# A change to a kernel

A Trainium2 kernel in Tile. Each change is traced through the code before it is run; then its result is given, and at the end why.

## The inputs

From the reference program:

~~~python
D_MODEL = 1024
BATCH = 1
SEQ = 256
DEPTH = 1
D_MIX = D_MODEL
D_ATT = D_MIX // 2
ATT_HEAD_DIM = 64
ATT_HEADS = D_ATT // ATT_HEAD_DIM
D_MLSTM = D_MIX - D_ATT
MLSTM_HEADS = 4
MLSTM_HEAD_DIM = D_MLSTM // MLSTM_HEADS
IN_WIDTH = 3 * D_ATT + 4 * D_MLSTM + 2 * MLSTM_HEADS
MOBA_BLOCK = 256
MOBA_TOPK = 3
MOBA_Q_CHUNK = 32
ROPE_THETA = 10000.0
MLSTM_CHUNK = 128
CONV_WIDTH = 4
N_GROUPS = 4
EXPERTS_PER_GROUP = 8
N_EXPERTS = N_GROUPS * EXPERTS_PER_GROUP
TOP_K_EXPERTS = 2
D_EXPERT = 512
MOE_BLOCK_ROWS = 256
NORM_EPS = 1e-6
NEG_INF = -1e30
DEPTH_2 = 2
N_MIXERS = 2
GRID_W = 64
Q_BLOCK = 128
EPS = 1e-6
A_HEAD_DIM = 64
A_N_HEADS = D_MODEL // (2 * A_HEAD_DIM)
A_ROT = A_HEAD_DIM // 4
ROPE_THETA_1D = 500000.0
B_HEAD_DIM = 128
B_N_HEADS = D_MODEL // B_HEAD_DIM
B_N_KV = max(1, B_N_HEADS // 4)
B_GROUP = B_N_HEADS // B_N_KV
ROPE_THETA_AXIAL = 10000.0
D_FF = -(-8 * D_MODEL // (3 * 256)) * 256
N_A_LAYERS = (DEPTH_2 + 1) // 2
N_B_LAYERS = DEPTH_2 // 2
def setup_inputs(seed=0):
    out = dict(first_inputs(seed))
    for name, value in second_inputs(seed + 1).items():
        if name != "x":
            out[name + "_2"] = value
    return out
def setup_inputs(seed=0):
    import zlib
    import numpy as np
    out = dict(_drawn_inputs(seed))
    spreads = {}
    factors = {'norm1_g': 8.0,
     'conv_b': 8.0,
     'attn_out_g': 8.0,
     'mlstm_out_g': 8.0,
     'norm2_g': 5.324,
     'b_rg': 8.0,
     'b_re': 8.0,
     'norm_f_g': 2.743,
     'ada_b_2': 3.591,
     'norm1_g_2': 8.0,
     'norm2_g_2': 7.206,
     'a_lam_k1_2': 4.352,
     'a_lam_q2_2': 64.0,
     'a_lam_k2_2': 200.0,
     'a_subln_g_2': 8.0,
     'b_qnorm_g_2': 8.0,
     'b_knorm_g_2': 8.0,
     'final_g_2': 7.179}
    for name, (base, spread) in spreads.items():
        noise = np.random.default_rng([zlib.crc32(name.encode()), seed]).standard_normal(out[name].shape)
        drawn = base * np.exp(spread * noise) if base else spread * noise
        out[name] = jnp.asarray(drawn.astype(out[name].dtype))
    for name, factor in factors.items():
        out[name] = (out[name] * factor).astype(out[name].dtype)
    return out
~~~

## The kernel

This version passes the check below. Parts that the changes do not touch are left out, as marked.

~~~python
import math
from contextlib import ExitStack
import numpy as np
import concourse.bass as bass
import concourse.tile as tile
from concourse import mybir
from concourse._compat import with_exitstack
F32 = mybir.dt.float32
F32R = mybir.dt.float32r
BF = mybir.dt.bfloat16
I32 = mybir.dt.int32
U32 = mybir.dt.uint32
AF = mybir.ActivationFunctionType
OP = mybir.AluOpType
AX = mybir.AxisListType
T, D = 256, 1024
TT, DC = T // 128, D // 128
EPS = 1e-6
NEG = -1e30
NE, CAP, FE = 32, 32, 512
FF = 2816
UNIT = 4096
RING = 4
AHEAD = 1
RING2, RINGC = 4, 1
OVERFLOW_AT = 4
FIN = ((0, 6), (6, 11))
FOUT = ((0, 3), (3, 6))
C_ID, C_IOTA, C_IOTAE, C_N = 0, 128, 160, 192
A_ONEH, A_FREQ, A_N = 0, 512, 544
X_CA, X_SA, X_CX, X_SX, X_N = 0, 16, 32, 160, 288
B_ID, B_TRI, B_MASK, B_MASKT, B_ONE, B_N = 0, 128, 256, 384, 512, 640
def constants():
    f = np.float32
    p = np.arange(128)[:, None]
    j = np.arange(128)[None, :]
    c = np.zeros((128, C_N), f)
    c[:, C_ID:C_ID + 128] = p == j
    c[:, C_IOTA:C_IOTA + 32] = np.arange(1, 33)
    c[:, C_IOTAE:C_IOTAE + 32] = np.arange(32)
    a = np.zeros((128, A_N), f)
    for h in range(4):
        a[h, A_ONEH + h * 128:A_ONEH + (h + 1) * 128] = 1
    a[:, A_FREQ:A_FREQ + 32] = f(10000.0) ** (-np.arange(32, dtype=f) / f(32))
    x = np.zeros((128, X_N), f)
    t = np.arange(T)
    fa = f(500000.0) ** (-np.arange(8, dtype=f) / f(8))
    ang = (t.astype(f)[:, None] * fa[None, :]).astype(f)
    x[:, X_CA:X_CA + 16] = np.cos(ang).reshape(2, 128, 8).transpose(1, 0, 2).reshape(128, 16)
    x[:, X_SA:X_SA + 16] = np.sin(ang).reshape(2, 128, 8).transpose(1, 0, 2).reshape(128, 16)
    fx = f(10000.0) ** (-np.arange(32, dtype=f) / f(32))
    ar = ((t // 64).astype(f)[:, None] * fx[None, :]).astype(f)
    ac = ((t % 64).astype(f)[:, None] * fx[None, :]).astype(f)
    an = np.stack([ar, ac], 1)
    x[:, X_CX:X_CX + 128] = np.cos(an).reshape(2, 128, 64).transpose(1, 0, 2).reshape(128, 128)
    x[:, X_SX:X_SX + 128] = np.sin(an).reshape(2, 128, 64).transpose(1, 0, 2).reshape(128, 128)
    m = np.zeros((128, B_N), f)
    m[:, B_ID:B_ID + 128] = p == j
    m[:, B_TRI:B_TRI + 128] = p < j
    m[:, B_MASK:B_MASK + 128] = np.where(j > p, f(NEG), f(0))
    m[:, B_MASKT:B_MASKT + 128] = np.where(p > j, f(NEG), f(0))
    m[:, B_ONE:B_ONE + 128] = 1
    return c, a, x, m
def lay_out(i):
    a = {k: np.asarray(v) for k, v in i.items()}
    f = np.float32
    cc = np.ascontiguousarray
    def cols(w):
        n = w.shape[1] // 512
        return cc(w.reshape(DC, 128, n, 512).transpose(2, 1, 0, 3)).reshape(n, 128, UNIT)
    def rows(w):
        k = w.shape[0] // 128
        w = w.reshape(k, 128, D).transpose(1, 0, 2)
        return cc(w).reshape(128, k * D)
    quads = ((0, 1), (3, 4), (2, 5))
    def ada(w):
        w = w.reshape(DC, 128, 6, 2, 512)
        q = np.stack([w[:, :, list(v)] for v in quads])
        q = q.reshape(3, 4, 2, 128, 4, 512).transpose(0, 1, 3, 2, 4, 5)
        return cc(q).reshape(3, 4, 128, UNIT)
    def pc(v):
        return v.reshape(-1, 128).T
    def mcol(b, n1, n2):
        b = b.reshape(6, D)
        return np.concatenate([pc(b[0]), pc(b[1]), pc(n1), pc(b[3]), pc(b[4]), pc(n2)], 1)
    o = {}
    o["x"] = cc(a["x"].reshape(T, D))
    o["cond"] = cc(np.stack([a["c"].reshape(DC, 128).T, a["c_2"].reshape(DC, 128).T], 1)).reshape(128, 2 * DC)
    o["pos"] = cc(a["positions"].reshape(TT, 128).T)
    o["const"], o["const_a"], o["const_x"], o["const_b"] = constants()
    o["ada"] = np.stack([ada(a["w_ada"][0]), ada(a["ada_w_2"][0]), ada(a["ada_w_2"][1])])
    mods = ((a["b_ada"][0], a["norm1_g"][0], a["norm2_g"][0]),
            (a["ada_b_2"][0], a["norm1_g_2"][0], a["norm2_g_2"][0]),
            (a["ada_b_2"][1], a["norm1_g_2"][1], a["norm2_g_2"][1]))
    o["mcol"] = cc(np.concatenate([mcol(*m) for m in mods], 1))
    o["brow"] = np.stack([m[0].reshape(6, 2, 512)[[2, 5]].reshape(4, 512) for m in mods])
    w = a["w_in"][0]
    o["w_in"] = cols(cc(w[:, 0:3584]))
    wg = np.zeros((D, 64), f)
    wg[:, 0:4] = w[:, 3584:3588]
    wg[:, 32:36] = w[:, 3588:3592]
    o["w_gate"] = cc(wg.reshape(DC, 128, 64).transpose(1, 0, 2)).reshape(128, DC * 64)
    o["b_gate"] = cc(a["b_gate"].reshape(2, 4).T)
    cw = np.concatenate([a["conv_w"][0], a["conv_b"]], 0)
    o["conv"] = cc(cw.reshape(5, DC, 128).transpose(2, 1, 0)).reshape(128, DC * 5)
    o["og"] = cc(np.concatenate([pc(a["attn_out_g"]), pc(a["mlstm_out_g"])], 1))
    o["w_out"] = rows(a["w_out"][0])
    wr = np.concatenate([a["w_rg"][0], a["w_re"][0]], 1)
    o["w_r"] = cc(wr.reshape(DC, 128, 36).transpose(1, 0, 2)).reshape(128, DC * 36)
    o["b_r"] = cc(np.concatenate([a["b_rg"], a["b_re"]], 1))
    def up(w):
        w = w.reshape(8, 4, 4, 2, 128, FE).transpose(0, 2, 4, 3, 1, 5)
        return cc(w).reshape(8, 4, 128, UNIT)
    o["w1"] = up(a["w1"][0])
    o["w3"] = up(a["w3"][0])
    o["w2"] = cc(a["w2"][0].reshape(8, 4, 4, 128, D).transpose(0, 2, 3, 1, 4)).reshape(8, 4, 128, UNIT)
    o["gf"] = np.stack([a["norm_f_g"], a["final_g_2"]])
    w = a["a_w_qkv_2"][0]
    qk = [w[:, z * D + p * 256:z * D + (p + 1) * 256] for p in range(4) for z in range(2)]
    v = [w[:, 2 * D + n * 512:2 * D + (n + 1) * 512] for n in range(2)]
    o["aqkv"] = cols(cc(np.concatenate(qk[0:2] + v[0:1] + qk[2:6] + v[1:2] + qk[6:8], 1)))
    o["awo"] = rows(a["a_w_o_2"][0])
    o["lam"] = cc(np.concatenate([a["a_lam_q1_2"], a["a_lam_k1_2"], a["a_lam_q2_2"], a["a_lam_k2_2"]], 1))
    o["sub_g"] = cc(a["a_subln_g_2"].T)
    o["qk_g"] = cc(np.concatenate([a["b_qnorm_g_2"], a["b_knorm_g_2"]], 1))
    w = a["b_w_qkv_2"][0]
    o["bqkv"] = cols(cc(np.concatenate([w[:, 1024:1536], w[:, 0:1024]], 1)))
    o["bwo"] = rows(a["b_w_o_2"][0])
    w = a["f_w_in_2"].reshape(2, D, 2, 22, 128).transpose(0, 1, 3, 2, 4)
    o["fin"] = np.stack([cols(cc(w[l]).reshape(D, 2 * FF)) for l in range(2)])
    o["fout"] = np.stack([rows(a["f_w_out_2"][l]) for l in range(2)])
    return o
@with_exitstack
def block_pair_kernel(ctx: ExitStack, tc: tile.TileContext, d, out, stop=None):
    nc = tc.nc
    ve, se, po, te, sy = nc.vector, nc.scalar, nc.gpsimd, nc.tensor, nc.sync
    cnt = [0]
    def mk(pool, shape, dt, tag, **kw):
        cnt[0] += 1
        return pool.tile(shape, dt, tag=tag, name=f"{tag}_{cnt[0]}", **kw)
    def new_pool(name, side="left"):
        st = ExitStack()
        return st.enter_context(tc.tile_pool(name=name, bufs=1, side=side, reuse_waits="tile")), st
    heap = {}
    def tk_(k, shape, dt):
        pool, n = heap[k]
        return mk(pool, shape, dt, f"k{k}", bufs=n)
    def t1(shape, dt=F32):
        return tk_(1, shape, dt)
    def t2(shape, dt=F32):
        return tk_(2, shape, dt)
    def t4(shape, dt=F32):
        return tk_(4, shape, dt)
    base = ctx.enter_context(tc.tile_pool(name="base", bufs=1))
    sm = ctx.enter_context(tc.tile_pool(name="sm", bufs=26))
    ring = ctx.enter_context(tc.tile_pool(name="ring", bufs=RING, side="right"))
    pp = ctx.enter_context(tc.tile_pool(name="ps", bufs=4, space=bass.MemoryType.PSUM))
    def psum():
        return mk(pp, [128, 512], F32, "b")
    def psum_g():
        return mk(pp, [128, 512], F32, "g")
    def small(n, dt=F32):
        assert n <= 32
        return mk(sm, [128, 32], dt, "s")[:, :n]
    units = []
    def plan(name, aps):
        units.extend((name, ap) for ap in aps)
    def ada_units(l, q):
        return [(f"ada{l}.{q}", d["ada"][l, q, u]) for u in range(4)]
    def plan_ada(l, q):
        units.extend(ada_units(l, q))
    def plan_rows(name, ap, k):
        plan(name, [ap[:, n * UNIT:min(k * D, (n + 1) * UNIT)] for n in range((k + 3) // 4)])
    def plan_ffn(l):
        for f in range(2):
            plan(f"fin{l}", [d["fin"][l, n] for n in range(*FIN[f])])
            plan(f"fout{l}", [d["fout"][l, :, n * UNIT:min(22 * D, (n + 1) * UNIT)] for n in range(*FOUT[f])])
    plan_ada(0, 0)
    ada2 = [u for q in (2, 1) for u in ada_units(0, q)]
    for n in range(7):
        plan("w_in", [d["w_in"][n]])
        units.append(ada2.pop(0))
    units.extend(ada2)
    plan_rows("w_out", d["w_out"], 8)
    for g in range(8):
        for k in ("w1", "w3", "w2"):
            plan(f"{k}.{g}", [d[k][g, u] for u in range(4)])
    second = len(units)
    plan_ada(1, 0)
    ada2 = [u for q in (2, 1) for u in ada_units(1, q)]
    for n in range(6):
        plan("aqkv", [d["aqkv"][n]])
        units.append(ada2.pop(0))
    units.extend(ada2)
    plan_rows("awo", d["awo"], 8)
    plan_ada(2, 0)
    plan_ffn(0)
    plan_ada(2, 1)
    ada2 = ada_units(2, 2)
    for n in range(3):
        plan("bqkv", [d["bqkv"][n]])
        units.append(ada2.pop(0))
    units.extend(ada2)
    plan_rows("bwo", d["bwo"], 8)
    plan_ffn(1)
    loaded, pos = [], [0]
    slots = {"pools": [(ring, RING)], "since": 0, "until": second}
    def set_slots(pools, until):
        slots.update(pools=pools, since=len(loaded), until=until)
    def prefetch(n):
        while len(loaded) < min(n, len(units)):
            i = len(loaded)
            name, ap = units[i]
            pool, nb = slots["pools"][0]
            if i < slots["until"]:
                k = (i - slots["since"]) % sum(n for _, n in slots["pools"])
                for pool, nb in slots["pools"][::-1]:
                    if k < nb:
                        break
                    k -= nb
            w = mk(pool, [128, UNIT], F32, "w", bufs=nb)
            sy.dma_start(w[:, :ap.shape[-1]], ap)
            loaded.append((name, w))
    def take(name):
        prefetch(pos[0] + sum(n for _, n in slots["pools"]))
        got, w = loaded[pos[0]]
        assert got == name, (got, name)
        loaded[pos[0]] = None
        pos[0] += 1
        return w
    def bcast(src, offset, n):
        return bass.AP(tensor=src.tensor, offset=src.offset + offset, ap=[[0, 128], [1, n]])
# ... lines 233 to 264 left out
    RS = -1.0 / 8192
    def rsqrt1(v):
        h = small(1, I32)
        ve.tensor_scalar(h, v.bitcast(I32), 1, None, op0=OP.logical_shift_right)
        y = small(1)
        ve.tensor_scalar(y.bitcast(I32), h, -1.0, float(0x5F3759DF), op0=OP.mult, op1=OP.add)
        for three in (3.0, 12.0, 768.0):
            a = small(1)
            ve.tensor_scalar(a, y, y, v, op0=OP.mult, op1=OP.mult)
            y2 = small(1)
            ve.scalar_tensor_tensor(y2, a, -three, y, op0=OP.add, op1=OP.mult)
            y = y2
        return y
    def mean_eps(ss, n, width):
        v = small(n)
        ve.tensor_scalar(v, ss, 1.0 / width, EPS, op0=OP.mult, op1=OP.add)
        return v
    def emit(steps):
        for _ in steps:
            pass
    def weave(*flows):
        live = [[0, n, steps] for steps, n in flows]
        while live:
            f = min(live, key=lambda f: (f[0] + 0.5) / f[1])
            f[0] += 1
            if next(f[2], live) is live:
                live.remove(f)
    def attention(n, ready, score, value, norm, turn, turn_ready=lambda: True):
        held, late = [], []
        def values():
            p, i, e = held.pop(0)
            value(p, i, e)
            if i == n - 1:
                late.append((p, norm(p)))
        for p in range(4):
            while not ready(p):
                yield
            for i in range(n):
                held.append((p, i, score(p, i)))
                if len(held) > AHEAD:
                    values()
                if late and i >= n // 2 and turn_ready():
                    turn(*late.pop(0))
                yield
# ... lines 309 to 315 left out
    def ada(l, q, ps):
        for u in range(4):
            w = take(f"ada{l}.{q}").rearrange("p (a j n) -> p a j n", a=2, j=4)
            for a in range(2):
                k = 2 * u + a
                for j in range(4):
                    te.matmul(ps[32 * j:32 * j + 32, :], scb[min(l, 1)][:, k, :], w[:, a, j, :],
                              start=k == 0, stop=k == DC - 1)
            yield
    def shift_scale(l, q, col, ps):
        yield from ada(l, q, ps)
        m = t2([128, 512])
        se.copy(m, ps)
        p2 = psum().rearrange("p (c n) -> p c n", c=4)
        for c in range(4):
            te.transpose(p2[:, c, :], m[:, c * 128:(c + 1) * 128], ident)
        ve.tensor_add(col.rearrange("p (j c) -> p j c", j=4), p2[:, :, 0:128:32].rearrange("p c j -> p j c"),
                      mcol[:, l, q, 0:16].rearrange("p (j c) -> p j c", j=4))
        ve.scalar_tensor_tensor(col[:, 8:16], col[:, 8:16], 1.0, mcol[:, l, q, 16:24], op0=OP.add, op1=OP.mult)
    def new_col(q):
        return mk(base, [128, 16], F32, f"col{q}")
    def gates(l, m, ps):
        po.memset(m, 0.0)
        po.dma_start(m[0:128:32, :], d["brow"][l])
        yield from ada(l, 2, ps)
        ve.tensor_add(m, ps, m)
    def spread(m, *gs):
        for j in range(4):
            po.partition_broadcast(gs[j // 2][:, j % 2 * 512:(j % 2 + 1) * 512], m[32 * j:32 * j + 1, :])
    parts = [None, 5]
    def split(w):
        wh = mk(parts[0], [128, 512], F32R, "wh", bufs=parts[1])
        wl = mk(parts[0], [128, 512], F32R, "wl", bufs=parts[1])
        se.copy(wh, w)
        ve.tensor_sub(wl, w, wh.bitcast(F32))
        return wh, wl
    def mm3(ps, ah, al, bh, bl, first, last):
        te.matmul(ps, ah, bh, start=first, stop=False, skip_group_check=True)
        te.matmul(ps, ah, bl, start=False, stop=False, skip_group_check=True)
        te.matmul(ps, al, bh, start=False, stop=last, skip_group_check=True)
    def halves(tag="", pool=None):
        return tuple([mk(pool or parts[0], [128, T], F32R, f"{tag}{n}{k}") for k in range(DC)] for n in ("hi", "lo"))
    def dense(w, hi, lo, evict):
        pss = [psum_g() for _ in range(TT)]
        for k in range(DC):
            wh, wl = split(w[:, k * 512:(k + 1) * 512])
            for t in range(TT):
                s = slice(t * 128, (t + 1) * 128)
                mm3(pss[t], hi[k][:, s], lo[k][:, s], wh, wl, k == 0, k == DC - 1)
            yield
        for t in range(TT):
            evict(t, pss[t])
    def dense_t(w, hi, lo, evict, bank):
        pss = [bank(), bank()]
        for k in range(DC):
            wh, wl = split(w[:, k * 512:(k + 1) * 512])
            for c in range(4):
                o = pss[c // 2][:, (c % 2) * T:(c % 2 + 1) * T]
                cs_ = slice(c * 128, (c + 1) * 128)
                mm3(o, wh[:, cs_], wl[:, cs_], hi[k], lo[k], k == 0 and c % 2 == 0, k == DC - 1 and c % 2 == 1)
            yield
        for i in range(2):
            evict(i, pss[i])
    def rows_into(w, ks, hi, lo, acc, first, last, lead=0, late=None):
        flush = late is None
        late = [] if flush else late
        def piece(t, n, i, c, wh, wl):
            s = slice(t * 128, (t + 1) * 128)
            mm3(acc[t][c], hi[i][:, s], lo[i][:, s], wh, wl, i == first, i == last)
        for n, i in enumerate(ks):
            for c in range(2):
                z = (n, i, c, *split(w[:, n * D + c * 512:n * D + (c + 1) * 512]))
                piece(0, *z)
                late.append(z)
                if len(late) > lead:
                    piece(1, *late.pop(0))
                yield
            flush = flush or i == last
        while flush and late:
            piece(1, *late.pop(0))
    def transpose_pairs(src, ks, evict):
        for k0 in range(0, len(ks), 2):
            ps = psum().rearrange("p (a n) -> p a n", a=2)
            for a in range(2):
                k = ks[k0 + a]
                for t in range(TT):
                    te.transpose(ps[:, a, t * 128:(t + 1) * 128], src[t][:, k * 128:(k + 1) * 128], ident)
            for a in range(2):
                evict(ks[k0 + a], ps[:, a, :])
    def modulate_into(hi, lo, col):
        def f(k, ps):
            a, b = col[:, 8 + k:9 + k], col[:, k:k + 1]
            se.activation(hi[k], ps, AF.Identity, bias=b, scale=a)
            full = t1([128, T])
            ve.tensor_scalar(full, ps, a, b, op0=OP.mult, op1=OP.add)
            po.tensor_sub(lo[k], full, hi[k].bitcast(F32))
        return f
    def scale_into(hi, lo, gain):
        def f(k, ps):
            a = gain(k)
            if a is None:
                se.copy(hi[k], ps)
                ve.tensor_sub(lo[k], ps, hi[k].bitcast(F32))
            else:
                se.activation(hi[k], ps, AF.Copy, scale=a)
                ve.scalar_tensor_tensor(lo[k], ps, a, hi[k].bitcast(F32), op0=OP.mult, op1=OP.subtract)
        return f
    def turn_into(hi, lo, gain, done, nh, k0=0):
        def f(p, oc):
            ps = psum()[:, :nh * T].rearrange("p (h n) -> p h n", h=nh)
            for t in range(TT):
                for h in range(nh):
                    te.transpose(ps[:, h, t * 128:(t + 1) * 128], oc[:, t, h, :], ident)
            for h in range(nh):
                scale_into(hi, lo, gain)(k0 + nh * p + h, ps[:, h, :])
            done.extend(range(k0 + nh * p, k0 + nh * (p + 1)))
        return f
    def out_proj(name, hi, lo, acc, done):
        late = []
        for u in range(2):
            w = take(name)
            for k in range(4 * u, 4 * u + 4):
                while not k in done:
                    yield
                yield from rows_into(w[:, k % 4 * D:(k % 4 + 1) * D], [k], hi, lo, acc, 0, 7, 3 * (k > 5), late)
    def rms_of(src):
        junk = t2([128, D], BF)
        ss = small(1)
        se.activation(junk, src, AF.Square, accum_out=ss)
        return rsqrt1(mean_eps(ss, 1, D))
    def normed(t, h):
        ve.tensor_scalar(h, x[t], rms_of(x[t]), RS, op0=OP.mult, op1=OP.mult)
        return h
    def add_gated(t, n, ps, g):
        s = slice(n * 512, (n + 1) * 512)
        tmp = t2([128, 512])
        ve.tensor_mul(tmp, ps, g[:, s])
        ve.tensor_add(x[t][:, s], x[t][:, s], tmp)
    def finish_with(t):
        sy.dma_start(out[t * 128:(t + 1) * 128], x[t])
    def head_norm(v, nh, w, dst, pre=None):
        sq = t2([128, 512])[:, :nh * w].rearrange("p (h e) -> p h e", h=nh)
        se.activation(sq, v, AF.Square)
        ss = small(nh)
        ve.reduce_sum(ss, sq, axis=AX.X)
        if pre is not None:
            ve.tensor_mul(ss, ss, pre)
            ve.tensor_mul(ss, ss, pre)
        r = rsqrt(mean_eps(ss, nh, w), nh)
        if pre is not None:
            ve.tensor_mul(r, r, pre)
        ve.tensor_mul(dst, v, r[:, :, None].to_broadcast([128, nh, w]))
    def rope_to(dst, src, cs1, cs2, shape):
        n = math.prod(shape[1:])
        def tmp():
            v = t1([128, 256])[:, :n]
            return v.rearrange("p (a b c) -> p a b c", a=shape[1], b=shape[2]) if len(shape) == 4 else v.rearrange(
                "p (a b) -> p a b", a=shape[1])
# ... lines 474 to 499 left out
    se.dma_start(con_a, d["const_a"])
    gates_w = t2([128, DC * 64])
    se.dma_start(gates_w, d["w_gate"])
    post = mk(paa, [128, TT], I32, "pos")
# ... lines 504 to 515 left out
    MG = 12582912.0
# ... lines 517 to 543 left out
    def store_q(dst, t, p2):
        se.activation(dst[:, :, t * 128:(t + 1) * 128], p2, AF.Copy, scale=0.125)
    def store_k(dst, t, p2):
        s = slice(t * 128, (t + 1) * 128)
        n = dst.shape[1]
        se.copy(dst[0:64, 0:n:2, s], p2[0:64])
        ve.tensor_copy(dst[64:128, 1:n:2, s], p2[64:128])
    def transpose4(r):
        p2 = psum().rearrange("p (a n) -> p a n", a=4)
        for a in range(4):
            te.transpose(p2[:, a, :], r[:, a * 128:(a + 1) * 128], ident)
        return p2
    def ev_qk(dst, store):
        def f(t, ps):
            rt = t2([128, 512])
            r = rt.rearrange("p (h e) -> p h e", h=8)
            v = ps.rearrange("p (h e) -> p h e", h=8)
            cs_ = tuple(z[:, t, None, :].to_broadcast([128, 8, 32]) for z in (cos1, sin1))
            rope_to((r[:, :, 0:32], r[:, :, 32:64]), (v[:, :, 0:32], v[:, :, 32:64]), cs_, cs_, [128, 8, 32])
            store(dst, t, transpose4(rt))
        return f
    fill_col = new_col(1)
    gm = t2([128, 512])
    def modulation():
        yield from gates(0, gm, psum_g())
        yield from shift_scale(0, 1, fill_col, psum_g())
# ... lines 570 to 575 left out
    for k in range(DC):
        s = slice(k * 64, k * 64 + 36)
        mm3(psg[:36, :T], gh[:, s], gl[:, s], hi[k], lo[k], k == 0, k == DC - 1)
    gz, gr, ge, gy = t2([128, 3 * 128]), t1([128, T]), t1([128, T]), t1([128, 128])
    for z in (gz, gr, ge, gy):
        po.memset(z, 0.0)
    def g4():
        return t1([4, T])
# ... lines 584 to 619 left out
    def load(v, src):
        tc.keep_in_program_order(po.dma_start(v, src))
        return v
# ... lines 623 to 639 left out
    def score(p, t):
# ... lines 641 to 644 left out
        for a in range(2):
            te.matmul(ps[:, a, :nk], qT[:, p, t * 128:(t + 1) * 128], kT[:, 2 * p + a, :nk], start=True, stop=False)
            te.matmul(ps[:, a, nk - 128:nk], idb, maskb, start=False, stop=True)
        ve.reduce_max(nmx[p][:, 2 * t:2 * t + 2], ps[:, :, :nk], axis=AX.X, negate=True)
        pr = mk(paa, [128, 2, T], F32, "pr", bufs=2)
        for a in range(2):
            i = slice(2 * t + a, 2 * t + a + 1)
            se.activation(pr[:, a, :nk], ps[:, a, :nk], AF.Exp, bias=nmx[p][:, i], accum_out=den[p][:, i])
        return pr
    def value(p, t, pr):
# ... lines 655 to 657 left out
        for a in range(2):
            for k in range(t + 1):
                te.transpose(p2[:, a, k, :], pr[:, a, k * 128:(k + 1) * 128], ident)
        pT = mk(paa, [128, 2, 2, 128], F32, "pT", bufs=2)
        se.copy(pT[:, :, :t + 1], p2[:, :, :t + 1])
        for a in range(2):
# ... lines 664 to 667 left out
    def result():
        return mk(paa, [128, TT, 1, 128], F32, "oc", bufs=2)
    def norm(p):
        oc = result()
        rd = small(4)
        ve.reciprocal(rd, den[p])
        head_norm(outs[p], 4, 64, oc.rearrange("p t o (h e) -> p (t o h) e", h=2), rd)
        return oc
    qkm = mk(paa, [128, DC, T], F32, "qkm")
    def conv_work(n):
        def ev(i, ps):
            for a in range(2):
                c = 4 * n + 2 * i + a
                u = ps[:, a * T:(a + 1) * T]
                acc = qkm[:, c, :]
                se.activation(acc, u, AF.Identity, bias=conv[:, c, 4:5], scale=conv[:, c, 3:4])
                for j in range(3):
                    z = 3 - j
                    ve.scalar_tensor_tensor(acc[:, z:], u[:, :T - z], conv[:, c, j:j + 1], acc[:, z:],
                                            op0=OP.mult, op1=OP.add)
            if n == 1 and i == 1:
                se.activation(qkm, qkm, AF.Silu)
        yield from dense_t(take("w_in"), hi, lo, ev, psum_g)
# ... lines 691 to 693 left out
    acc, done = [], []
    stage = {"vx": False}
    def dense_work():
        for n in range(2):
# ... lines 698 to 711 left out
    def mscore(h, t):
# ... lines 713 to 715 left out
        te.matmul(ps[:, 0, 0:n], con_a[:, A_ONEH + h * 128:A_ONEH + (h + 1) * 128], gz[:, z0:z0 + n],
                  start=True, stop=False)
        te.matmul(ps[:, 0, n - 128:n], idb, masktb, start=False, stop=True)
        for b in range(t + 1):
            te.matmul(ps[:, 1, b * 128:(b + 1) * 128], qkm[:, 4 + h, b * 128:(b + 1) * 128],
                      qkm[:, h, t * 128:(t + 1) * 128], start=True, stop=True)
        ex = mk(paa, [128, 2, T], F32, "pr", bufs=2)[:, 0, :]
        for b in range(t + 1):
            c = (0,) if t == 0 else (4, 1)
# ... lines 725 to 728 left out
    def mvalue(h, t, ex):
        if t == 0:
            mouts[h] = psum()[:, 0:260].rearrange("p (t e) -> p t e", t=2)
        for b in range(t + 1):
            te.matmul(mouts[h][:, t, :], ex[:, b * 128:(b + 1) * 128], vx[:, b, h, :], start=b == 0, stop=b == t)
    def mnorm(h):
        oc = result()
        dn, dm, dr = small(2), small(2), small(2)
        se.activation(dn[:, :, None], mouts[h][:, :, 128:129], AF.Abs)
        ve.tensor_max(dm, dn, gcol[:, 2:4, h])
        ve.reciprocal(dr, dm)
        head_norm(mouts[h][:, :, 0:128], 2, 128, oc.rearrange("p t o e -> p (t o) e"), dr)
        return oc
    turn_heads = turn_into(oh, ol, lambda k: og[:, k:k + 1], done, 1, 4)
    def mturn(h, oc):
        ve.tensor_mul(oc[:, :, 0, :], oc[:, :, 0, :], so[0][:, :, h * 128:(h + 1) * 128])
        turn_heads(h, oc)
    def mixers():
        yield from attention(2, lambda p: True, score, value, norm,
                             turn_into(oh, ol, lambda k: og[:, k:k + 1], done, 1))
        while not stage["vx"]:
            yield
        yield from attention(2, lambda h: True, mscore, mvalue, mnorm, mturn, lambda: len(so) > 0)
    weave((mixers(), 22), (dense_work(), 52))
    heap[2] = (pa, 2)
    attn_a.close()
    ring2, ring2_close = new_pool("ring2", "right")
    set_slots([(ring, RING), (ring2, RING2)], second)
    prefetch(pos[0] + RING + RING2)
    for t in range(TT):
        for c in range(2):
            add_gated(t, c, acc[t][c], g1)
    phase_a.close()
    if stop == "a":
        ring2_close.close()
        for t in range(TT):
            finish_with(t)
        return
    col = fill_col
    pb, phase_b = new_pool("pb")
    heap.update({1: (pb, 2), 2: (pb, 3), 4: (pb, 1)})
    wr = mk(pb, [128, DC, 36], F32, "wr")
    br = mk(pb, [128, 36], F32, "br")
    po.dma_start(wr, d["w_r"].rearrange("p (c k) -> p c k", k=36))
    po.dma_start(br, bcast(d["b_r"], 0, 36))
    shift = t4([128, DC, 128])
    ve.tensor_copy(shift, col[:, 0:DC, None].to_broadcast([128, DC, 128]))
    ps = psum()
    for k in range(DC):
        te.matmul(ps[:, 0:36], shift[:, k, :], wr[:, k, :], start=k == 0, stop=k == DC - 1)
    ve.tensor_add(br, br, ps[:, 0:36])
    hT = mk(pb, [128, TT, DC, 128], F32, "xg", bufs=2)
    lgs, rs = [], []
    for t in range(TT):
        for c in range(2):
            ps = psum().rearrange("p (a n) -> p a n", a=4)
            for a in range(4):
                k = 4 * c + a
                te.transpose(ps[:, a, :], x[t][:, k * 128:(k + 1) * 128], ident)
                if a % 2:
                    se.activation(hT[:, t, k, :], ps[:, a, :], AF.Copy, scale=col[:, 8 + k:9 + k])
                else:
                    ve.tensor_scalar(hT[:, t, k, :], ps[:, a, :], col[:, 8 + k:9 + k], None, op0=OP.mult)
        r = small(1)
        ve.tensor_scalar(r, rms_of(x[t]), RS, None, op0=OP.mult)
        rs.append(r)
        ps = psum()
        for k in range(DC):
            te.matmul(ps[:, 0:36], hT[:, t, k, :], wr[:, k, :], start=k == 0, stop=k == DC - 1)
        lg = mk(pb, [128, 40], F32, f"lg{t}")
        po.memset(lg[:, 4:8], -3.0e38)
        ve.scalar_tensor_tensor(lg[:, 0:4], ps[:, 0:4], r, br[:, 0:4], op0=OP.mult, op1=OP.add)
        ve.scalar_tensor_tensor(lg[:, 8:40], ps[:, 4:36], r, br[:, 4:36], op0=OP.mult, op1=OP.add)
        lgs.append(lg)
    Mb, W = [], []
    for t in range(TT):
        g8, gi = small(8), small(8, U32)
        ve.max(g8, lgs[t][:, 0:8])
        ve.max_index(gi, g8, lgs[t][:, 0:8])
        ng, gs, gw = small(1), small(1), small(1)
        ve.tensor_scalar(ng, g8[:, 0:1], -1.0, None, op0=OP.mult)
        gex = small(4)
        se.activation(gex, lgs[t][:, 0:4], AF.Exp, bias=ng, accum_out=gs)
        ve.reciprocal(gw, gs)
        gif = small(1)
        ve.tensor_copy(gif, gi[:, 0:1])
        g4h = small(4)
        ve.tensor_scalar(g4h, con[:, C_IOTAE:C_IOTAE + 4], gif, NEG * 1.5, op0=OP.not_equal, op1=OP.mult)
        el = small(32)
        ve.tensor_add(el.rearrange("p (g e) -> p g e", g=4), lgs[t][:, 8:40].rearrange("p (g e) -> p g e", g=4),
                      g4h[:, :, None].to_broadcast([128, 4, 8]))
        e8, ei = small(8), small(8, U32)
        ve.max(e8, el)
        ve.max_index(ei, e8, el)
        ne, es, er = small(1), small(1), small(1)
        ve.tensor_scalar(ne, e8[:, 0:1], -1.0, None, op0=OP.mult)
        ex2 = small(2)
        se.activation(ex2, e8[:, 0:2], AF.Exp, bias=ne, accum_out=es)
        ve.reciprocal(er, es)
        w2_ = small(2)
        ve.tensor_scalar(w2_, ex2, gw, er, op0=OP.mult, op1=OP.mult)
        eif = small(2)
        ve.tensor_copy(eif, ei[:, 0:2])
        o1, o2 = small(32), small(32)
        ve.tensor_scalar(o1, con[:, C_IOTAE:C_IOTAE + 32], eif[:, 0:1], None, op0=OP.is_equal)
        ve.tensor_scalar(o2, con[:, C_IOTAE:C_IOTAE + 32], eif[:, 1:2], None, op0=OP.is_equal)
        mb = mk(pb, [128, 32], BF, f"mb{t}")
        ve.tensor_add(mb, o1, o2)
        Mb.append(mb)
        wt = mk(pb, [128, 32], F32, f"wt{t}")
        ve.tensor_scalar(wt, o1, w2_[:, 0:1], None, op0=OP.mult)
        ve.scalar_tensor_tensor(wt, o2, w2_[:, 1:2], wt, op0=OP.mult, op1=OP.add)
        W.append(wt)
    rank = []
    for t in range(TT):
        ps = psum()
        if t:
            te.matmul(ps[:, 0:32], oneb, Mb[0], start=True, stop=False)
        te.matmul(ps[:, 0:32], trib, Mb[t], start=t == 0, stop=True)
        rk = mk(pb, [128, NE], F32, f"rank{t}")
        ve.scalar_tensor_tensor(rk, ps[:, 0:32], 1.0, Mb[t], op0=OP.add, op1=OP.mult)
        rank.append(rk)
    h2h, h2l = [], []
    for t in range(TT):
        hh = mk(pb, [128, D], F32R, f"h2h{t}")
        hl = mk(pb, [128, D], F32R, f"h2l{t}")
        se.activation(hh, x[t], AF.Copy, scale=rs[t])
        ve.scalar_tensor_tensor(hl, x[t], rs[t], hh.bitcast(F32), op0=OP.mult, op1=OP.subtract)
        h2h.append(hh)
        h2l.append(hl)
    def dispatch(rank, s):
        E = slice(8 * s, 8 * s + 8)
        xg = mk(pb, [128, DC, 256], F32, "xg", bufs=2)
        pwT = mk(pb, [128, 2, T], F32, "pwT", bufs=2)
        P = []
        for t in range(TT):
            p = mk(pb, [128, 8, CAP], F32R, f"P{t}")
            ve.tensor_tensor(p, rank[t][:, E, None].to_broadcast([128, 8, CAP]),
                             con[:, None, C_IOTA:C_IOTA + CAP].to_broadcast([128, 8, CAP]), op=OP.is_equal)
            P.append(p)
        for k in range(DC):
            if k % 2 == 0:
                ps = psum().rearrange("p (a n) -> p a n", a=2)
            n = 0
            for t in range(TT):
                for z in (h2h[t], h2l[t]):
                    te.matmul(ps[:, k % 2, :], z[:, k * 128:(k + 1) * 128], P[t], start=n == 0, stop=n == 3)
                    n += 1
            if k % 2:
                se.activation(xg[:, k, :], ps[:, 1, :], AF.Identity, bias=col[:, k:k + 1], scale=col[:, 8 + k:9 + k])
            else:
                ve.tensor_scalar(xg[:, k, :], ps[:, 0, :], col[:, 8 + k:9 + k], col[:, k:k + 1], op0=OP.mult, op1=OP.add)
        ps = psum().rearrange("p (a n) -> p a n", a=2)
        for t in range(TT):
            pw = t1([128, 8, CAP])
            ve.tensor_mul(pw, P[t].bitcast(F32), W[t][:, E, None].to_broadcast([128, 8, CAP]))
            for a in range(2):
                te.transpose(ps[:, a, t * 128:(t + 1) * 128], pw[:, 4 * a:4 * a + 4, :], ident)
        se.copy(pwT, ps)
        return xg, pwT
    def expert_up(g, xg, up):
        pss = []
        for nm in ("w1", "w3"):
            ps = psum_g()
            for k in range(DC):
                for j in range(4):
                    c0 = (g % 2 * 4 + j) * CAP
                    te.matmul(ps[32 * j:32 * j + 32, :], xg[:, k, c0:c0 + CAP], up(nm, k, j),
                              start=k == 0, stop=k == DC - 1)
            pss.append(ps)
        sg = t2([128, FE])
        se.activation(sg, pss[0], AF.Silu)
        ve.tensor_mul(sg, pss[1], sg)
        hT = t2([128, 4, 128])
        se.copy(hT, transpose4(sg))
        return hT
    def expert_down(g, hT, pwT, down):
        ys = [psum_g(), psum_g()]
        for f in range(4):
            for hf in range(2):
                for j in range(4):
                    te.matmul(ys[hf][32 * j:32 * j + 32, :], hT[:, f, 32 * j:32 * j + 32], down(f, j, hf),
                              start=f == 0, stop=f == 3)
        yg = t4([128, D])
        for hf in range(2):
            s = slice(hf * 512, (hf + 1) * 512)
            ve.tensor_mul(yg[:, s], ys[hf], g2[:, s])
            for t in range(TT):
                ps = psum()
                te.matmul(ps, pwT[:, g % 2, t * 128:(t + 1) * 128], yg[:, s], start=True, stop=True)
                ve.tensor_add(x[t][:, s], x[t][:, s], ps)
    def overflow():
        ps = psum()
        for t in range(TT):
            te.matmul(ps[:, 0:32], oneb, Mb[t], start=t == 0, stop=t == TT - 1)
        most = small(1)
        ve.reduce_max(most, ps[:, 0:32], axis=AX.X)
        m1 = small(1, I32)
        ve.tensor_scalar(m1, most, -1.0, None, op0=OP.add)
        more = mk(pb, [128, 1], I32, "more")
        ve.tensor_scalar(more, m1, 5, None, op0=OP.logical_shift_right)
        n_more = nc.values_load(more[0:1, 0:1], min_val=0, max_val=(T - 1) // CAP)
        later = [mk(pb, [128, NE], F32, f"later{t}") for t in range(TT)]
        for t in range(TT):
            ve.tensor_copy(later[t], rank[t])
        def piece(nm, g, u, c):
            w = t2([128, 512])
            sy.dma_start(w, d[nm][g, u, :, c * 512:(c + 1) * 512])
            return w
        with tc.If(n_more > 0):
            with tc.For_i(0, n_more):
                for t in range(TT):
                    ve.tensor_scalar(later[t], later[t], -float(CAP), None, op0=OP.add)
                for g in range(8):
                    if g % 2 == 0:
                        xg, pwT = dispatch(later, g // 2)
                    hT = expert_up(g, xg, lambda nm, k, j: piece(nm, g, k // 2, k % 2 * 4 + j))
                    expert_down(g, hT, pwT, lambda f, j, hf: piece("w2", g, f, 2 * j + hf))
    nxt = dispatch(rank, 0)
    for g in range(8):
        if False:
            overflow()
        if g % 2 == 0:
            xg, pwT = nxt
        held = {}
        def unit(nm, u, g=g, held=held):
            if (nm, u) not in held:
                held[nm, u] = take(f"{nm}.{g}")
            return held[nm, u]
        hT = expert_up(g, xg, lambda nm, k, j: unit(nm, k // 2)[:, (k % 2 * 4 + j) * 512:(k % 2 * 4 + j + 1) * 512])
        if g % 2 == 0 and g < 6:
            nxt = dispatch(rank, g // 2 + 1)
        if g == 6:
            gf = mk(pb, [128, D], F32, "xg", bufs=2)
            po.dma_start(gf, bcast(d["gf"], 0, D))
        expert_down(g, hT, pwT, lambda f, j, hf: unit("w2", f)[:, (2 * j + hf) * 512:(2 * j + hf + 1) * 512])
    ring2_close.close()
    if stop == "b":
        phase_b.close()
        for t in range(TT):
            finish_with(t)
        return
    ringc, _ = new_pool("ringc", "right")
    ctx.enter_context(_)
    set_slots([(ring, RING), (ringc, RINGC)], len(units))
    rows_, rows_close = new_pool("rows", "right")
    xn = []
    for t in range(TT):
        u = mk(rows_, [128, D], F32, f"xn{t}")
        ve.tensor_mul(u, x[t], gf)
        junk = t2([128, D], BF)
        s1, s2 = small(1), small(1)
        se.activation(junk, x[t], AF.Square, accum_out=s1)
        junk = t2([128, D], BF)
        se.activation(junk, u, AF.Square, accum_out=s2)
        r1 = small(1)
        ve.tensor_scalar(r1, rsqrt1(mean_eps(s1, 1, D)), RS, None, op0=OP.mult)
        s3 = small(1)
        ve.tensor_scalar(s3, s2, r1, r1, op0=OP.mult, op1=OP.mult)
        r2 = small(1)
        ve.tensor_scalar(r2, rsqrt1(mean_eps(s3, 1, D)), r1, RS, op0=OP.mult, op1=OP.mult)
        se.activation(x[t], u, AF.Copy, scale=r1)
        ve.tensor_scalar(u, u, r2, None, op0=OP.mult)
        xn.append(u)
    phase_b.close()
    pc, phase_c = new_pool("pc")
    ctx.enter_context(phase_c)
    parts[:] = [pc, 4]
    heap.update({1: (pc, 7), 2: (pc, 3)})
    col0 = new_col(0)
    emit(shift_scale(1, 0, col0, psum_g()))
    def new_tiles(pool, nt):
        def exps():
            return mk(pool, [128, 2, T], F32, "pr", bufs=2)
        def exps_t():
            return mk(pool, [128, nt, 128], F32, "pT", bufs=2)
        return exps, exps_t
    def pair_result(pool):
        return mk(pool, [128, TT, 2, 128], F32, "oc", bufs=2)
    def diff_attention(pool, hi, lo, fill):
        exps, exps_t = new_tiles(pool, 2)
        kTs = [mk(pool, [128, 4, T], F32, f"kT{i}") for i in range(3)]
        for k in kTs:
            po.memset(k, 0.0)
        qTs, vs = [], []
        def project_qk():
            q = mk(pool, [128, 2, T], F32, "qT", bufs=3)
            k = kTs[len(qTs) % 3]
            def ev(t, ps):
                rt = mk(pool, [128, 512], F32, "rt", bufs=2)
                r = rt.rearrange("p (h e) -> p h e", h=8)
                v = ps.rearrange("p (h e) -> p h e", h=8)
                se.copy(r[:, :, 16:64], v[:, :, 16:64])
                cs_ = tuple(con_x[:, None, o + 8 * t:o + 8 * t + 8].to_broadcast([128, 8, 8]) for o in (X_CA, X_SA))
                rope_to((r[:, :, 0:8], r[:, :, 8:16]), (v[:, :, 0:8], v[:, :, 8:16]), cs_, cs_, [128, 8, 8])
                p2 = transpose4(rt)
                store_q(q, t, p2[:, 0:2])
                store_k(k, t, p2[:, 2:4])
            yield from dense(take("aqkv"), hi, lo, ev)
            qTs.append(q)
            next(fill)
        def project_v():
            v = mk(pool, [128, TT, 512], F32, "vh", bufs=2)
            yield from dense(take("aqkv"), hi, lo, lambda t, ps: se.copy(v[:, t, :], ps))
            vs.append(v)
            next(fill)
        def project():
            yield from project_qk()
            yield from project_qk()
            yield from project_v()
            yield from project_qk()
        nmx, den, outs = {}, {}, {}
        def score(p, i):
            h, t = i // 2, i % 2
            if i == 0:
                nmx[p], den[p] = small(8), small(8)
            ps = psum().rearrange("p (a n) -> p a n", a=2)
            for a in range(2):
                te.matmul(ps[:, a, :], qTs[p][:, h, t * 128:(t + 1) * 128], kTs[p % 3][:, 2 * h + a, :],
                          start=True, stop=True)
            c = [slice(4 * a + 2 * t + h, 4 * a + 2 * t + h + 1) for a in range(2)]
            ve.reduce_max(nmx[p][:, 2 * i:2 * i + 2], ps, axis=AX.X, negate=True)
            pr = exps()
            for a in range(2):
                se.activation(pr[:, a, :], ps[:, a, :], AF.Exp, bias=nmx[p][:, 2 * i + a:2 * i + a + 1],
                              accum_out=den[p][:, c[a]])
            rd, cf = small(1), small(1)
            ve.reciprocal(rd, den[p][:, c[1]])
            ve.tensor_scalar(cf, rd, den[p][:, c[0]], nlam, op0=OP.mult, op1=OP.mult)
            ve.scalar_tensor_tensor(pr[:, 0, :], pr[:, 1, :], cf, pr[:, 0, :], op0=OP.mult, op1=OP.add)
            return pr
        def value(p, i, pr):
            h, t = i // 2, i % 2
            if i == 0:
                outs[p] = psum().rearrange("p (i e) -> p i e", i=4)
            p2 = psum().rearrange("p (k n) -> p k n", k=4)
            for k in range(2):
                te.transpose(p2[:, k, :], pr[:, 0, k * 128:(k + 1) * 128], ident)
            pT = exps_t()
            se.copy(pT, p2[:, 0:2, :])
            v0 = (2 * p + h) % 4 * 128
            for k in range(2):
                te.matmul(outs[p][:, 2 * t + h, :], pT[:, k, :], vs[p // 2][:, k, v0:v0 + 128], start=k == 0, stop=k == 1)
        def norm(p):
            oc = pair_result(pool)
            rd = small(4)
            ve.reciprocal(rd, den[p][:, 0:4])
            head_norm(outs[p], 4, 128, oc.rearrange("p t h e -> p (t h) e"), rd)
            return oc
        emit(project_qk())
        emit(project_v())
        return project(), 38, 4, lambda p: len(qTs) > p and len(vs) > p // 2, score, value, norm
    def axial_attention(pool, hi, lo, fill):
        exps, exps_t = new_tiles(pool, 4)
        axc = {}
        for i in (1, 0):
            for t in range(TT):
                for nm, o in (("c", 0), ("s", X_SX - X_CX)):
                    for z in range(2):
                        v = mk(pool, [128, 2, 32], F32, f"ax{i}{t}{nm}{z}")
                        po.tensor_mul(v, grid[:, o + 64 * t:o + 64 * t + 64].rearrange("p (a c) -> p a c", a=2),
                                      qk_g[:, i, :].rearrange("p (a b c) -> p a b c", a=2, b=2)[:, :, z, :])
                        if i == 0:
                            po.tensor_scalar(v, v, 128.0 ** -0.5, None, op0=OP.mult)
                        axc[i, t, nm, z] = v
        kT = mk(pool, [128, 2, T], F32, "kT")
        vb = mk(pool, [128, TT, 256], F32, "vb")
        qTs = []
        def norm_rope(srcs, nh, i, store):
            ss = small(TT * nh)
            for t in range(TT):
                sq = mk(pool, [128, 512], F32, "rt", bufs=3)[:, :nh * 128].rearrange("p (h e) -> p h e", h=nh)
                se.activation(sq, srcs[t], AF.Square)
                ve.reduce_sum(ss[:, t * nh:(t + 1) * nh], sq, axis=AX.X)
            r = rsqrt(mean_eps(ss, TT * nh, 128), TT * nh)
            for t in range(TT):
                qn = mk(pool, [128, 512], F32, "rt", bufs=3)[:, :nh * 128].rearrange("p (h e) -> p h e", h=nh)
                ve.tensor_mul(qn, srcs[t], r[:, t * nh:(t + 1) * nh, None].to_broadcast([128, nh, 128]))
                rt = mk(pool, [128, 512], F32, "rt", bufs=3)
                v4 = qn.rearrange("p h (a b c) -> p h a b c", a=2, b=2)
                r4 = rt[:, :nh * 128].rearrange("p (h a b c) -> p h a b c", h=nh, a=2, b=2)
                cs1, cs2 = (tuple(axc[i, t, nm, z][:, None].to_broadcast([128, nh, 2, 32]) for nm in "cs")
                            for z in range(2))
                rope_to((r4[:, :, :, 0], r4[:, :, :, 1]), (v4[:, :, :, 0], v4[:, :, :, 1]), cs1, cs2, [128, nh, 2, 32])
                p2 = psum().rearrange("p (a n) -> p a n", a=4)
                for a in range(nh):
                    te.transpose(p2[:, a, :], rt[:, a * 128:(a + 1) * 128], ident)
                se.copy(store[:, :, t * 128:(t + 1) * 128], p2[:, 0:nh])
        def both(evict):
            pss = []
            def f(t, ps):
                pss.append(ps)
                if t == TT - 1:
                    evict(pss)
            return f
        def ev_kv(pss):
            for t in range(TT):
                se.copy(vb[:, t, :], pss[t][:, 256:512])
            norm_rope([ps[:, 0:256].rearrange("p (h e) -> p h e", h=2) for ps in pss], 2, 1, kT)
        def project():
            q = mk(pool, [128, 4, T], F32, "qT", bufs=2)
            yield from dense(take("bqkv"), hi, lo, both(
                lambda pss: norm_rope([ps.rearrange("p (h e) -> p h e", h=4) for ps in pss], 4, 0, q)))
            qTs.append(q)
            next(fill)
        nmx, den, outs = {}, {}, {}
        def score(p, t):
            if t == 0:
                nmx[p], den[p] = small(4), small(4)
            ps = psum().rearrange("p (a n) -> p a n", a=2)
            for a in range(2):
                te.matmul(ps[:, a, :], qTs[p // 2][:, 2 * (p % 2) + a, t * 128:(t + 1) * 128], kT[:, p // 2, :],
                          start=True, stop=True)
            ve.reduce_max(nmx[p][:, 2 * t:2 * t + 2], ps, axis=AX.X, negate=True)
            pr = exps()
            for a in range(2):
                i = slice(2 * t + a, 2 * t + a + 1)
                se.activation(pr[:, a, :], ps[:, a, :], AF.Exp, bias=nmx[p][:, i], accum_out=den[p][:, i])
            return pr
        def value(p, t, pr):
            if t == 0:
                outs[p] = psum().rearrange("p (i e) -> p i e", i=4)
            p2 = psum().rearrange("p (a k n) -> p a k n", a=2, k=2)
            for a in range(2):
                for k in range(2):
                    te.transpose(p2[:, a, k, :], pr[:, a, k * 128:(k + 1) * 128], ident)
# ... lines 1155 to 1160 left out
        def norm(p):
            oc = pair_result(pool)
            rd = small(4)
            ve.reciprocal(rd, den[p])
            ve.tensor_mul(oc.rearrange("p t h e -> p (t h) e"), outs[p], rd[:, :, None].to_broadcast([128, 4, 128]))
            return oc
# ... lines 1167 to 1171 left out
    for l in range(2):
# ... lines 1173 to 1179 left out
        def modulation(l=l, gm=gm):
            yield from gates(l + 1, gm, psum_g())
            if not l:
                yield from shift_scale(1, 1, col1, psum_g())
# ... lines 1184 to 1187 left out
        def dense_work(name=("awo", "bwo")[l]):
            yield from project
            yield from fill
            g1.append(mk(pool, [128, D], F32, ("vh", "qT")[l], bufs=2))
            spread(gm, g1[0], g2)
            acc.extend([psum_g(), psum_g()] for _ in range(TT))
            yield from out_proj(name, oh, ol, acc, done)
# ... lines 1195 to 1217 left out
                def ev_up(i, ps, n=n):
                    sg = t1([128, T])
                    se.activation(sg, ps[:, 0:T], AF.Silu)
                    ve.tensor_mul(sg, ps[:, T:2 * T], sg)
                    h = mk(pf, [128, T], F32R, f"fh{len(fh)}")
                    se.copy(h, sg)
                    w = mk(pf, [128, T], F32R, f"fl{len(fl)}")
                    po.tensor_sub(w, sg, h.bitcast(F32))
                    fh.append(h)
                    fl.append(w)
# ... lines 1228 to 1251 left out
def kernel(**inputs):
    import concourse.bacc as bacc
    from concourse.bass_utils import run_bass_kernel_spmd
    arrays = {f"in_{k}_dram": v for k, v in lay_out(inputs).items()}
    nc = bacc.Bacc("TRN2", target_bir_lowering=False, num_devices=1)
    d = {}
    for k, a in arrays.items():
        d[k[3:-5]] = nc.dram_tensor(k, a.shape, mybir.dt.from_np(a.dtype), kind="ExternalInput").ap()
    out = nc.dram_tensor("out_0_dram", (T, D), F32, kind="ExternalOutput").ap()
# ... lines 1261 to 1265 left out
~~~

## The check

Each version is built for the chip and then run in the instruction-level simulator with its race detector on. The run must end, and the outputs must be finite and agree with the reference within bounds. A version can fail by a data race, a semaphore race, a deadlock, NaN or inf, wrong values, a read of memory that it has not written, or a refusal by the build. The simulator fills memory that was never written with NaN and refuses most reads of bytes that still belong to an earlier tile. Tile gives a tile its slot at its first write; tiles of one tag take their slots in the order in which the code first writes them, while other ready work may be reordered; a deadlock over slots is found when the kernel is built. The race detector takes semaphore waits and drains, with what follows from them, as order. Queue order serves between TensorE's matmuls and transposes, except in the row-tile case below; on another engine it does not order a compute instruction's write after an earlier compute instruction's read, whatever the distance. It also counts as data races, when nothing orders them, two engines on one PSUM bank and 32-partition quadrant, reads included; two matmuls from different row tiles of one tiling mode into one bank and quadrant; and two Pool instructions in which different Q7 cores both read or both write the same 16 partitions, the cores being counted from each operand's start partition. A wait on an engine's compute instruction covers its earlier compute instructions. Most reads of SBUF or PSUM bytes last written under another tensor's name are refused, padding included.

## Change 1, to the kernel above

~~~diff
--- before.py
+++ after.py
@@ -23,7 +23,7 @@
 RING = 4
 AHEAD = 1
 RING2, RINGC = 4, 1
-OVERFLOW_AT = 4
+OVERFLOW_AT = 6
 FIN = ((0, 6), (6, 11))
 FOUT = ((0, 3), (3, 6))
 C_ID, C_IOTA, C_IOTAE, C_N = 0, 128, 160, 192
@@ -932,7 +932,7 @@
         for t in range(TT):
             ve.tensor_copy(later[t], rank[t])
         def piece(nm, g, u, c):
-            w = t2([128, 512])
+            w = mk(pb, [128, 512], F32, "piece", bufs=2)
             sy.dma_start(w, d[nm][g, u, :, c * 512:(c + 1) * 512])
             return w
         with tc.If(n_more > 0):
@@ -946,7 +946,7 @@
                     expert_down(g, hT, pwT, lambda f, j, hf: piece("w2", g, f, 2 * j + hf))
     nxt = dispatch(rank, 0)
     for g in range(8):
-        if False:
+        if g == OVERFLOW_AT:
             overflow()
         if g % 2 == 0:
             xg, pwT = nxt
~~~

### Trace

1. The diff, hunk by hunk.
   - `OVERFLOW_AT` goes from 4 to 6. Nothing printed reads it while the guard is `if False:`.
   - `piece` takes its tile from pool `pb`, tag `piece`, 2 slots of 2048 bytes a partition, instead of tag `k2` (3 slots).
   - `if False:` becomes `if g == OVERFLOW_AT:`, so `overflow()` is emitted once, before `xg, pwT = nxt` at g = 6. New tiles are `more`, `later0`, `later1` and `piece`. It also uses `xg`, `pwT`, `P0`, `P1`, `k1`, `k2`, `k4`, `s` and PSUM tags `b` and `g`.

2. The count.
   - `te.matmul(ps[:, 0:32], oneb, Mb[t], start=t == 0, stop=t == TT - 1)` puts each expert's total over 256 tokens in every partition. `Mb` is live because its tags `mb0` and `mb1` have no later tile.
   - `reduce_max` reads PSUM on VectorE, which is legal. `m1` is max - 1, and a shift by 5 gives 0 for 1..32, 1 for 33..64 and 7 for 256. The bound `(T - 1) // CAP` is 7, and the maximum is at least 16, so it is never negative.
   - `more` is written in full before `values_load` reads `[0:1, 0:1]`.

3. Are the ranks right? `rk` is (earlier count + 1) times the mask, so unchosen entries are 0. After one subtraction of 32, ranks 33..64 become 1..32 and unchosen ones -32, which match nothing in `C_IOTA` 1..32. Trip 2 handles 65..96. If the count is 0, the block is skipped and `x` is untouched. If it is 1 or more, the dropped tokens are added, as the reference needs. No value is counted twice.

4. Could `xg` deadlock?
   - At g = 4, `dispatch(rank, 3)` fills one of two slots, read by experts 6 and 7 after the block. The other slot held dispatch 2, last read in `expert_up` of g = 5, already emitted.
   - Inside the body, inner g = 0 writes A in the free slot, and A's last read is inner g = 1. Inner g = 2 writes B, and A's slot is free by then. Inner g = 4 and 6 repeat it.
   - Slots come from a free pool, so the held slot need not be next in rotation. `pwT` has the same lifetimes: A's last read is `expert_down` of inner g = 1, before B. At most two are live, which closes both.

5. `piece` slots. For w1, k = 0, j = 0..3 makes four tiles, each read by one matmul before the next is created. The middle trip k = 3, j = 2 reads unit 1, column block 6; the last, k = 7, j = 3, reads unit 3, block 7. This matches `(k % 2 * 4 + j) * 512`. For w2, f = 3, hf = 1, j = 3 reads block 7, as `(2 * j + hf) * 512` does. The DMA writes all 512 columns under the read name, and two slots suffice. Inside the block `k2` then holds only `sg` and `hT`.

6. Can the sync queue block? Piece DMAs follow weight prefetches. `take` prefetches to pos + 8 over eight ring slots, so the furthest unit needs the slot of unit pos - 1, whose matmuls are all emitted. No `take` is inside the block, so its body uses no ring slot.

7. PSUM. Count, dispatch, the transposes of `expert_up` and down-projection use `b`; up and down use two `g` tiles at a time. No outer accumulation is open at g = 6, since `expert_down` of g = 5 is complete. Row and column tile use is that of the main path, and each group's first matmul has `start`.

8. Lifetimes. `P0` and `P1` were last read in dispatch 3; `h2h`, `h2l`, `W` and `rank` have no successor in their tags. `k4` holds one `yg` at a time. `gf` takes an `xg` slot only after `expert_up` of g = 6, when the block's tiles are finished.

9. Space.
   - `pb`: 2048 + 6144 + 4096 + 16384 + 4096 + 2048 + 16384 + 1152 + 144 + 320 + 128 + 256 + 256 = 53456; the new tiles add about 288 and 4096, making 57840.
   - The rings take 131072 and `sm` 3328. Together that is 192240 of about 212992 bytes, the Trainium skill's SBUF page giving about 208 KiB usable. About 20752 remain for `base`.
   - The `base` tiles visible by use (`x` 8192, constants, `mcol`, `scb`, `g2`) come to perhaps 17 to 20 KB. Their allocations are left out, so the total cannot be formed. No overflow is shown, but the margin is narrow.

10. Weighing. Tile makes the waits inside the block and barriers at the back edge. The riskiest access is the read of dispatch 3's `xg` after four inner dispatches over two slots; the last read of each inner tile before the next dispatch closes it. The remaining doubt is space, which would be a build refusal. The forecast is a pass.

Verdict before the run: it passes the check (chance of passing: 69 in 100).

### Result

The version deadlocked.

~~~text
DeadlockException: Deadlock detected!
Tile xg_870_3537 (needed by I-3522, BassTileConditionalBlock from kernel.py::938) is waiting for a slot of tag 'xg' of pool 'pb' (bufs=2); only 1 of that tag's slots is held (by xg_818_3229), but this control-flow block can't start until as many are free as its body uses.
Tile w_1780_6324 (needed by I-6325, InstDMACopy from kernel.py::222) is waiting for a slot of tag 'w' of pool 'ring' (bufs=4); all of that tag's slots are held by w_1779_6314, w_847_3398, w_848_3408, w_849_3418.
Tile w_1784_6355 (needed by I-6356, InstDMACopy from kernel.py::222) is waiting for a slot of tag 'w' of pool 'ring2' (bufs=4); all of that tag's slots are held by w_855_3440, w_856_3450, w_857_3460, w_858_3470.
If the tiles on a line above must be live at the same time, raise bufs= for their tag or give some of them another tag.
  line 1261, in kernel: with tile.TileContext(nc) as tc:
~~~

## Trying a fix

The block from line 938, `with tc.If(n_more > 0):`, waits for tag `xg` of pool `pb`, which has `bufs=2`. Its body calls `dispatch(later, g // 2)` four times, enough to use both slots, and it cannot start until both are free. One is held by `xg_818_3229`: `nxt = dispatch(rank, g // 2 + 1)` at g = 4 fills it for experts 6 and 7, whose reads follow the block. The changed guard places the block inside that lifetime, which starts the cycle. Step 4 counted tiles live at one moment, not the slots reserved at entry. `pwT` has the same lifetime and count. The `ring` and `ring2` lines follow: weights of g = 6 are read only after the block. A repair must leave no outer `xg` or `pwT` live across it; separate tags would add up to 20480 bytes where space is narrow.

~~~diff
--- before.py
+++ after.py
@@ -949,4 +949,5 @@
         if g == OVERFLOW_AT:
             overflow()
+            nxt = dispatch(rank, g // 2)
         if g % 2 == 0:
             xg, pwT = nxt
@@ -957,5 +958,5 @@
             return held[nm, u]
         hT = expert_up(g, xg, lambda nm, k, j: unit(nm, k // 2)[:, (k % 2 * 4 + j) * 512:(k % 2 * 4 + j + 1) * 512])
-        if g % 2 == 0 and g < 6:
+        if g % 2 == 0 and g < 6 and g + 2 != OVERFLOW_AT:
             nxt = dispatch(rank, g // 2 + 1)
         if g == 6:
~~~

At g = 4 the early dispatch is skipped, and experts 6 and 7 get theirs after `overflow()`. The last outer `xg` and `pwT` before the block end with g = 5, so both slots of each can be free, as can `P0`, `P1`, `k1`, `k2`, `k4` and the PSUM tags. `rank` is never changed, so values hold. Space stays as traced, about 20752 bytes for `base`, and may still be refused. A fault in the loop could also have been hidden; a pass is the likelier outcome. Chance of passing: 75 in 100.

The patched version passed the check.

The pass confirms that the patch cures the fault: the block fits and `overflow()` stays at g = 6, though nothing was run on a chip and no run shows a loop trip. It gives up the dispatch for experts 6 and 7 beside earlier expert work. The cause's "A repair must leave no outer `xg` or `pwT` live across it" is too strong: giving the block's tiles tags of their own would also end the wait, for up to 20480 bytes, if they fit. Whether `bufs=3` on both would be enough is not shown, since the body writes four tiles of each tag and might use the third slot too.

## Why change 1 failed

A control-flow block in Tile is scheduled as one unit, and it starts only when each tag has as many slots free as the tiles first written in its body use; the build's message states that wait for `xg`. A tile written before the block and scheduled to be read only after it keeps its slot throughout. Here the body uses both slots of the tag, so the wait cannot end. Before the change `if False:` kept the block out of the program, and the early dispatch was safe with two slots.

On a chip. The build stops while the instructions are being ordered, so no program exists and nothing reaches a chip.

The trace in hindsight. Step 4 went wrong. It found the right tile, "read by experts 6 and 7 after the block", and then let the body run on the one remaining slot: "A's slot is free by then." That counts tiles live at one moment, while the block needs its whole share of slots at entry. "At most two are live" therefore closed neither `xg` nor `pwT`.

Step 10 named this access as the riskiest and closed it with the same reasoning. Step 6's slot count for the rings holds: with the `xg` and `pwT` overlap gone, the `w` waits went too, without any change to the rings. Step 9's space doubt did not come true, since the patched version, which adds no tile space, was built and passed.

To carry over. When a Tile `If` or loop block is placed between a tile's write and its last read and its body does not use that tile, count that outer tile against its tag's `bufs` together with all the slots the block's body uses, because the block waits for all of them before it starts.
